# Decay and bonus rows as a bf16 high/low pair, a new split of the offset work between engines, and a single slot per trip for the chunk sums in a chunked WKV kernel

A Trainium2 kernel in Tile, reviewed for correctness before it was run.

## The reference

~~~python
import numpy as np
def setup_inputs():
    batch, seq_len, d_model = (16, 2048, 256)
    return {'w': np.random.randn(d_model).astype(np.float32) * 0.1, 'u': np.random.randn(d_model).astype(np.float32), 'k': np.random.randn(batch, seq_len, d_model).astype(np.float32), 'v': np.random.randn(batch, seq_len, d_model).astype(np.float32)}
def reference(w: np.ndarray, u: np.ndarray, k: np.ndarray, v: np.ndarray) -> np.ndarray:
    batch, seq_len, d_model = k.shape
    output = np.zeros_like(v)
    for b in range(batch):
        aa = np.zeros(d_model, dtype=np.float32)
        bb = np.zeros(d_model, dtype=np.float32)
        pp = np.full(d_model, -1e+38, dtype=np.float32)
        for t in range(seq_len):
            kk = k[b, t, :].copy()
            vv = v[b, t, :].copy()
            ww = u + kk
            qq = np.maximum(pp, ww)
            e1 = np.exp(pp - qq)
            e2 = np.exp(ww - qq)
            output[b, t, :] = (e1 * aa + e2 * vv) / (e1 * bb + e2 + 1e-08)
            ww = pp - w + kk
            qq = np.maximum(ww, kk)
            e1 = np.exp(ww - qq)
            e2 = np.exp(kk - qq)
            aa = e1 * aa + e2 * vv
            bb = e1 * bb + e2
            pp = qq
    return output.astype(np.float32)
import numpy as _np_drawn
_drawn = setup_inputs
def setup_inputs():
    _np_drawn.random.seed(64133007)
    return _drawn()
~~~

## The kernel before

This version passed the check below.

~~~python
from contextlib import ExitStack
import concourse.bass as bass
import concourse.tile as tile
from concourse import bass_utils, mybir
from concourse._compat import with_exitstack
F32 = mybir.dt.float32
F32R = mybir.dt.float32r
BF16 = mybir.dt.bfloat16
ALU = mybir.AluOpType
ACT = mybir.ActivationFunctionType
@with_exitstack
def kernel_body(
    ctx: ExitStack,
    tc: tile.TileContext,
    w: bass.AP,
    u: bass.AP,
    k: bass.AP,
    v: bass.AP,
    out: bass.AP,
):
    nc = tc.nc
    K = tc.keep_in_program_order
    PE, DVE, SC, POOL, SP = nc.tensor, nc.vector, nc.scalar, nc.gpsimd, nc.sync
    B, T, Dm = k.shape
    HS = 64
    TC = 2 * HS
    NST = T // TC
    D = 2 * Dm
    NP = 4 * NST
    RING = 12
    AHEAD = 6
    LAG = 10
    RS = 2.0 ** -20
    CAP = 54.0
    ON_DVE = (0, 1, NST - 1)
    consts = ctx.enter_context(tc.tile_pool(name="consts", bufs=1))
    kpool = ctx.enter_context(tc.tile_pool(name="kpool", bufs=AHEAD))
    vpool = ctx.enter_context(tc.tile_pool(name="vpool", bufs=5))
    vbpool = ctx.enter_context(tc.tile_pool(name="vbpool", bufs=4))
    rpool = ctx.enter_context(tc.tile_pool(name="rpool", bufs=6))
    small = ctx.enter_context(tc.tile_pool(name="small", bufs=2))
    tiny = ctx.enter_context(tc.tile_pool(name="tiny", bufs=1))
    ps = ctx.enter_context(tc.tile_pool(name="ps", bufs=1, space=bass.MemoryType.PSUM))
    kr_of, vr_of, VB = {}, {}, {}
    def v_mode(n):
        return "dma" if n >= LAG and n % 4 == 3 else "dve"
    def rows_of(x, n):
        c, p = divmod(n, 4)
        return x[4 * p:4 * p + 4, c * TC:(c + 1) * TC, :].rearrange("n t d -> t n d")
    def load_k(n, queue=SP):
        kr_of[n] = kpool.tile([128, 4, Dm], F32, tag="kr", name="kr")
        K(queue.dma_start(out=kr_of[n], in_=rows_of(k, n)))
    def load_v(n, queue=SP):
        if v_mode(n) == "dma":
            VB[n] = vbpool.tile([128, 4, Dm], BF16, tag="vb", name="vb")
            K(POOL.dma_start(out=VB[n], in_=rows_of(v, n)))
        else:
            vr_of[n] = vpool.tile([128, 4, Dm], F32, tag="vr", name="vr")
            K(queue.dma_start(out=vr_of[n], in_=rows_of(v, n)))
    def load(n):
        for x, f in ((n - 1, load_v), (n, load_k)) if n < LAG + AHEAD else ((n, load_k), (n, load_v)):
            if x < NP and (f == load_k or v_mode(x) != "dma"):
                f(x)
    def matrix(name, dt):
        return consts.tile([128, 128], dt, tag=name, name=name)
    def fill(ap, value):
        K(DVE.memset(ap.bitcast(F32) if ap.dtype == F32R else ap, value))
    GE, NE = ALU.is_ge, ALU.not_equal
    def select(ap, cmp, fill, base, cm, pattern):
        K(POOL.affine_select(out=ap, in_=ap, pattern=pattern, compare_op=cmp,
                             fill=fill, base=base, channel_multiplier=cm))
    M1, I1, Lx, COf = [matrix(x, F32) for x in ("M1", "I1", "Lx", "COf")]
    wuf = consts.tile([128, 2, Dm], F32, tag="wuf", name="wuf")
    CB_of = [consts.tile([128, 4, 128], BF16, tag=f"CB{j}", name=f"CB{j}") for j in range(2)]
    idle = CB_of[1].rearrange("p b x -> p (b x)")
    OH = consts.tile([128, 56], BF16, tag="OH", name="OH")
    Sel = consts.tile([128, 3, 2, 2, 4, 2], F32, tag="Sel", name="Sel")
    def load_row(eng, r, g0, x):
        K(eng.dma_start(out=wuf.rearrange("(g r) n d -> r g n d", r=32)[r, g0:4], in_=bass.AP(
            tensor=x.tensor, offset=x.offset, ap=[[0, 4 - g0], [0, 2], list(x.ap[0])])))
    K(POOL.memset(wuf[:, 0], 0.0))
    fill(wuf[:, 1], 0.0)
    fill(idle, 0.0)
    fill(M1, -1.0)
    fill(I1, 0.0)
    load_k(0)
    load_row(SC, 0, 0, w)
    load_row(SC, 1, 2, u)
    for n in range(1, AHEAD):
        load_k(n)
        load_v(n - 1)
    K(SC.preload_act_table_set("natural_log_exp_and_others"))
    for q in range(2):
        K(POOL.iota(COf[64 * q:64 * q + 64, :], pattern=[[0, 2], [1, HS]], base=-HS // 2 - q, channel_multiplier=0,
                    allow_small_or_imprecise_dtypes=True))
    select(M1, GE, 0.0, -1, -1, [[1, 128]])
    select(I1, NE, 1.0, 0, -1, [[1, 128]])
    for g in (2, 3):
        select(COf, NE, 1.0, -32 * g - 1, 1, [[0, 128]])
    NLE, NLZ, CO = matrix("NLE", F32R), matrix("NLZ", F32R), matrix("CO", F32R)
    K(DVE.tensor_scalar(NLE, M1, 0.5, None, ALU.add))
    for h in range(2):
        fill(NLE[HS * h:HS * h + HS, HS * (1 - h):HS * (2 - h)], 0.0)
    K(DVE.tensor_tensor(NLZ, NLE, I1, ALU.add))
    K(DVE.tensor_copy(CO, COf))
    fill(Lx, 1.0)
    fill(Sel, 0.0)
    fill(OH, 0.0)
    for h in range(2):
        fill(OH[HS * h:HS * h + HS, 24 + h:25 + h], 1.0)
        fill(OH[HS * h:HS * h + 1, 32 + h:33 + h], 1.0)
    for j, r in ((0, 0), (1, 8), (2, 64)):
        for h in range(2):
            select(Sel[:, j, h], NE, 1.0, -r - h, 1, [[-16, 2], [-2, 4], [-32, 2]])
    select(Lx, GE, 0.0, -1, -1, [[1, 128]])
    for h in range(2):
        select(Lx, NE, 1.0, -(HS * h + HS - 1), 1, [[0, 128]])
    WU = consts.tile([128, D], F32R, tag="WU", name="WU")
    mats = {"OH": OH, "Sel": Sel.rearrange("p a h n c i -> p (a h) n (c i)")}
    def out_matrices(*names):
        if "L" in names:
            for h in range(2):
                fill(Lx[HS * h:HS * h + HS, HS * (1 - h):HS * (2 - h)], 0.0)
        for name in names:
            x, f = I1 if name[0] == "I" else Lx, RS if name[-1] == "N" else 1.0
            mats[name] = matrix(name, BF16)
            K(DVE.tensor_single_scalar(mats[name], x, f, op=ALU.mult))
    EZR = consts.tile([128, 4, RING, 2, D], BF16, tag="EZR", name="EZR")
    KM = {}
    PS = ps.tile([128, 8, D], F32, tag="PS", name="PS")
    DENB, NUMB, MISC = PS[:, 4:6, :], PS[:, 6, :], PS[:, 7, :]
    TURNS = LAG
    def half(n, z):
        j = (2 * n + z) % 3 if n < TURNS else z
        return PS[:, 2 * j:2 * j + 2, :]
    def ez(n):
        return EZR[:, :, n % RING]
    def round_k(n):
        km = consts.tile([128, 4, Dm], F32R, tag=f"km{n % 2}", name="km") if n < 2 else KM[n - 2]
        K(DVE.tensor_copy(km, kr_of.pop(n)))
        KM[n] = km
    def logs(n):
        km = KM[n].rearrange("p (i n) d -> p i (n d)", i=2)
        def rows(q):
            for i in range(2):
                g = 32 * (2 * q + i)
                K(PE.matmul(half(n, q)[:, i, :], CO[g:g + 32, :], WU[g:g + 32, :], start=True, stop=False,
                            tile_position=(g, 0), skip_group_check=True))
        def steps(q):
            for i in range(2):
                K(PE.matmul(half(n, q)[:, i, :], (NLE, NLZ)[q], km[:, i, :], start=False, stop=True,
                            skip_group_check=True))
        rows(0)
        rows(1)
        steps(0)
        steps(1)
    def exps(n):
        if n < TURNS:
            for q in range(2):
                K(SC.activation(ez(n)[:, q], half(n, q), ACT.Exp))
        else:
            K(SC.activation(ez(n)[:, 0:2], PS[:, 0:4, :].rearrange("p (q i) x -> p q i x", q=2), ACT.Exp))
    def cast_v(n):
        mode = v_mode(n)
        if mode == "dma":
            return
        vb = vbpool.tile([128, 4, Dm], BF16, tag="vb", name="vb")
        vr = vr_of.pop(n)
        if mode == "act":
            K(SC.activation(vb, vr, ACT.Copy))
        elif mode == "pool":
            K(POOL.tensor_copy(vb, vr))
        else:
            K(DVE.tensor_copy(vb, vr))
        VB[n] = vb
    def times_v(n):
        vb = VB.pop(n).rearrange("p (i n) d -> p i (n d)", i=2)
        K(DVE.tensor_mul(ez(n)[:, 2:4], ez(n)[:, 0:2], vb.unsqueeze(1).broadcast_to([128, 2, 2, D])))
    st = {}
    A_of = [consts.tile([128, 6, 32], F32, tag=f"A{j}", name=f"A{j}") for j in range(2)]
    LL_of = [consts.tile([128, 2, 32, 3], F32, tag=f"LL{j}", name=f"LL{j}") for j in range(2)]
    F_of, P_of = [[consts.tile([128, 32, 3], F32, tag=f"{x}{j}", name=f"{x}{j}") for j in range(2)] for x in "FP"]
    AB_of = [consts.tile([128, 2, 2, 32], F32, tag=f"AB{j}", name=f"AB{j}") for j in range(2)]
    def state_start():
        fill(CB_of[0], 0.0)
        K(DVE.memset(LL_of[0][:, 0, :, 0:1], -100.0))
        K(DVE.memset(LL_of[1][:, 1, :, 2:3], 0.0))
        for F in F_of:
            K(DVE.memset(F[:, :, 0:1], -1.0e30))
        K(DVE.memset(AB_of[0][:, :, 0, :], 0.0))
    def sums(n):
        c, p = divmod(n, 4)
        t = MISC[:, 0:Dm]
        for o in range(2):
            x = 24 - 16 * o - 2 * p
            for j in range(4):
                q, i = divmod(j, 2)
                K(PE.matmul(t[32 * j:32 * j + 32, :], mats["OH"][:, x:x + 32],
                            ez(n)[:, 2 * q, i, Dm * o:Dm * o + Dm],
                            start=p == 0 and o == 0, stop=p == 3 and o == 1,
                            tile_position=(0, 32 * j), skip_group_check=True))
    def copy_sums(c):
        ts = tiny.tile([128, Dm], F32, tag="ts", name="ts")
        if c == NST - 1:
            K(DVE.tensor_copy(ts, MISC[:, 0:Dm]))
        else:
            K(SC.activation(ts, MISC[:, 0:Dm], ACT.Copy))
        st[c, "ts"] = ts
    def turn(c):
        TS = MISC[:, Dm:Dm + 192].rearrange("p (a n e m) -> p a n e m", a=6, n=2, e=2)
        ts = st.pop((c, "ts"))
        for e in range(2):
            K(PE.matmul(TS[:, :, :, e, :], ts[:, 128 * e:128 * e + 128], mats["Sel"], start=True, stop=True,
                        skip_group_check=True))
        st[c, "TS"] = TS.rearrange("p a n e m -> p a (n e m)")
    def state_logs(c):
        K(SC.activation(LL_of[c % 2][:, :, :, 1:3].rearrange("p a m h -> p a h m"),
                        st[c, "TS"][:, 0:4, :].rearrange("p (a h) x -> p a h x", a=2), ACT.Ln))
    def state_frames(c):
        E = DVE if c in ON_DVE else POOL
        LL, F = LL_of[c % 2], F_of[c % 2]
        for h, x in enumerate((LL_of[(c + 1) % 2][:, 1, :, 2:3], LL[:, 1, :, 1:2])):
            K(E.tensor_tensor(F[:, :, 1 + h:2 + h], x, LL[:, 1, :, 1 + h:2 + h], ALU.add))
    def state_scan(c):
        flat = [x.rearrange("p m s -> p (m s)") for x in (P_of[c % 2], F_of[c % 2], LL_of[c % 2][:, 0])]
        K(DVE.tensor_tensor_scan(*flat, 0.0, ALU.add, ALU.max))
    def state_offsets(c):
        E = DVE if c in ON_DVE else POOL
        A, P, F = [x[c % 2] for x in (A_of, P_of, F_of)]
        out = A.rearrange("p h m -> p m h")
        Q = tiny.tile([128, 32, 2], F32, tag="Q", name="Q")
        K(E.tensor_tensor(Q, P[:, :, 0:2], F[:, :, 1:3], ALU.add))
        K(E.tensor_tensor(out[:, :, 0:2], Q, P[:, :, 1:3], ALU.subtract))
        K(E.tensor_single_scalar(out[:, :, 2:4], Q, CAP, op=ALU.min))
        K(E.tensor_single_scalar(out[:, :, 4:6], P[:, :, 1:3], -1.0, op=ALU.mult))
        K(E.tensor_copy(LL_of[(c + 1) % 2][:, 0, :, 0:1], P[:, :, 2:3]))
    def state_weights(c):
        G = tiny.tile([128, 6, 32], F32, tag="G", name="G")
        K(SC.activation(G, A_of[c % 2], ACT.Exp))
        st[c, "G"] = G
    def state_chain(c):
        G, TS = st[c, "G"], st.pop((c, "TS"))
        AB = AB_of[c % 2]
        tb = tiny.tile([128, 2, 2, 32], F32, tag="tb", name="tb")
        if c:
            x = tiny.tile([128, 2, 32], F32, tag="x", name="x")
            K(DVE.tensor_mul(x, AB[:, :, 0, :], G[:, 0, :].unsqueeze(1).broadcast_to([128, 2, 32])))
        K(DVE.tensor_mul(tb, TS.rearrange("p (a h) x -> p a h x", a=3)[:, 0:3:2],
                         G[:, 4:6, :].unsqueeze(1).broadcast_to([128, 2, 2, 32])))
        K(DVE.tensor_add(AB[:, :, 1, :], x, tb[:, :, 0, :]) if c else DVE.tensor_copy(AB[:, :, 1, :], tb[:, :, 0, :]))
        CB = CB_of[c % 2]
        K(DVE.tensor_mul(bass.AP(tensor=CB.tensor, offset=CB.offset, ap=[list(CB.ap[0]), [64, 2], [32, 2], [129, 4], [4, 8]]),
                         AB.rearrange("p a h (b m) -> p a h b m", b=4),
                         G[:, 2:4, :].rearrange("p h (b m) -> p h b m", b=4).unsqueeze(1).broadcast_to([128, 2, 2, 4, 8])))
        st[c, "tb"] = tb
    def state_next(c):
        G, tb = st.pop((c, "G")), st.pop((c, "tb"))
        AB, nxt = AB_of[c % 2], AB_of[(c + 1) % 2]
        y = tiny.tile([128, 2, 32], F32, tag="y", name="y")
        K(POOL.tensor_mul(y, AB[:, :, 1, :], G[:, 1, :].unsqueeze(1).broadcast_to([128, 2, 32])))
        K(POOL.tensor_add(nxt[:, :, 0, :], y, tb[:, :, 1, :]))
        if 4 * c + 11 < NP:
            load_v(4 * c + 11)
    def turn_back(c):
        t = MISC[:, Dm:Dm + 128]
        for b in range(4):
            K(PE.matmul(t, CB_of[c % 2][:, b, :], mats["Id"], start=b == 0 and c == NST - 1, stop=b == 3,
                        skip_group_check=True))
        st[c, "CT"] = t
    def inject(c):
        cb = small.tile([128, 128], BF16, tag="cb", name="cb")
        K(DVE.tensor_copy(cb, st.pop((c, "CT"))))
        r0 = 4 * c % RING
        for q in range(2):
            for h in range(2):
                r, x = HS * h + HS - 1, 32 * (2 * q + h)
                K(POOL.dma_start(
                    out=EZR[r:r + 1, 2 * q, r0:r0 + 4, :, :].rearrange("o p i (b x) -> o (p i b) x", b=4),
                    in_=cb[x:x + 32, :]))
    RD = {}
    def den(n):
        for m, q in (("L", 0), ("Id", 1)):
            for i in range(2):
                K(PE.matmul(DENB[:, i, :], mats[m], ez(n)[:, q, i, :], start=q == 0, stop=q == 1,
                            skip_group_check=True))
    def recip(n, between=lambda: None):
        rd = rpool.tile([128, 2, D], F32, tag="rd", name="rd")
        for i in (slice(0, 1), slice(1, 2)) if n == NP - 1 else (slice(0, 2),):
            K(SC.activation(rd[:, i, :], DENB[:, i, :], ACT.Ln, scale=RS))
            between()
            K(SC.activation(rd[:, i, :], rd[:, i, :], ACT.Exp, scale=-1.0))
        RD[n] = rd
    def num(n, bank, i):
        for m, q in (("LN", 2), ("IdN", 3)):
            K(PE.matmul(bank, mats[m], ez(n)[:, q, i, :], start=q == 2, stop=q == 3, skip_group_check=True))
    def mult(n, bank, i):
        rd = RD[n]
        K(DVE.tensor_mul(rd[:, i, :], bank, rd[:, i, :]))
    def store(n):
        K(SP.dma_start(out=rows_of(out, n), in_=RD.pop(n).rearrange("p i (n d) -> p (i n) d", n=2)))
    def last_outputs(n, H):
        c, p = divmod(n, 4)
        for i in range(2):
            mult(n, H[:, i, :], i)
            for j, eng in ((0, SP), (1, SC)):
                b = 4 * p + 2 * i + j
                K(eng.dma_start(out=out[b, c * TC:(c + 1) * TC, :], in_=RD[n][:, i, Dm * j:Dm * j + Dm]))
    later = {}
    for c in range(NST):
        s = 4 * c + 3
        plan = [(s + 1, "act" if s + 1 < LAG else "recip", copy_sums), (s + 1, "pe", turn),
                (s + 2, "act", state_logs), (s + 2, "mid", state_frames), (s + 2, "scan", state_scan), (s + 2, "scan", state_offsets),
                (s + 3, "recip", state_weights), (s + 3, "chain", state_chain),
                (s + 4, "nums", turn_back), (s + 4, "mid", inject), (s + 4, "mid", state_next)]
        if c == 0:
            plan = [(s + 1, "act", copy_sums), (s + 1, "pe", turn), (s + 2, "act", state_logs),
                    (s + 2, "chain", state_frames), (s + 2, "chain", state_scan), (s + 2, "chain", state_offsets),
                    (s + 3, "act", state_weights), (s + 3, "chain", state_chain),
                    (s + 4, "logs", turn_back), (s + 4, "logs", inject), (s + 4, "round", state_next)]
        if c == 1:
            plan = [(s + 1, "act", copy_sums), (s + 1, "pe", turn), (s + 2, "act", state_logs),
                    (s + 2, "chain", state_frames), (s + 2, "chain", state_scan), (s + 2, "chain", state_offsets)] + plan[6:]
        if c == NST - 1:
            plan = [(s + 1, "copy", copy_sums), (s + 1, "turn", turn),
                    (s + 1, "post", state_logs), (s + 1, "mid", state_frames), (s + 1, "mid", state_scan), (s + 1, "mid", state_offsets),
                    (s + 2, "post", state_weights), (s + 2, "first", state_chain),
                    (s + 3, "turn", turn_back), (s + 3, "first", inject)]
        for slot, where, f in plan:
            later.setdefault((slot, where), []).append((f, c))
    def small_work(n, where):
        for f, c in later.pop((n, where), []):
            f(c)
    def idle_matmuls(n, bank):
        for _ in range(n):
            K(PE.matmul(bank, idle[:, 0:128], idle, start=True, stop=True, skip_group_check=True))
    idle_matmuls(10, MISC)
    round_k(0)
    K(SC.activation(WU, wuf.rearrange("p n d -> p (n d)"), ACT.Copy))
    logs(0)
    round_k(1)
    cast_v(0)
    for n in range(LAG):
        load(n + AHEAD)
        exps(n)
        if n % 4 == 0 and n:
            sums(n - 1)
        small_work(n, "act")
        small_work(n, "logs")
        logs(n + 1)
        if n % 4:
            sums(n - 1)
        small_work(n, "pe")
        idle_matmuls(2, NUMB)
        times_v(n)
        small_work(n, "chain")
        round_k(n + 2)
        small_work(n, "round")
        cast_v(n + 1)
        if n < 4:
            (state_start, lambda: out_matrices("L"), lambda: out_matrices("IdN", "LN"),
             lambda: out_matrices("Id"))[n]()
    for n in range(LAG, NP):
        q, qp = n - LAG, n - LAG - 1
        load(n + AHEAD)
        if qp >= 0:
            num(qp, NUMB, 0)
        den(q)
        small_work(n, "nums")
        if n % 2 == 0:
            sums(n - 1)
        exps(n)
        small_work(n, "act")
        recip(q, lambda: small_work(n, "recip"))
        if qp >= 0:
            mult(qp, NUMB, 0)
        small_work(n, "mid")
        if n + 2 < NP:
            round_k(n + 2)
        if n + 1 < NP:
            cast_v(n + 1)
        else:
            times_v(n)
        if qp >= 0:
            num(qp, NUMB, 1)
            mult(qp, NUMB, 1)
        small_work(n, "scan")
        if qp >= 0:
            store(qp)
        if n + 1 < NP:
            times_v(n)
            small_work(n, "chain")
            logs(n + 1)
        else:
            den(q + 1)
        if n % 2:
            sums(n - 1)
        small_work(n, "pe")
    sums(NP - 1)
    small_work(NP, "copy")
    late = []
    for n in range(NP, NP + LAG + 1):
        q, qp = n - LAG, n - LAG - 1
        H = PS[:, 2 * (n % 2):2 * (n % 2) + 2, :]
        for i in range(2):
            num(qp, H[:, i, :], i)
        small_work(n, "turn")
        if q < NP:
            recip(q, lambda: small_work(n, "recip"))
        small_work(n, "post")
        if q + 1 < NP:
            den(q + 1)
        small_work(n, "first")
        if qp == NP - 1:
            last_outputs(qp, H)
            break
        late.append((qp, H))
        if n != NP + 1:
            for x, bank in late:
                mult(x, bank, slice(0, 2))
                store(x)
            late = []
        small_work(n, "mid")
    assert not later
_INS = ['w', 'u', 'k', 'v']
_OUTS = [((16, 2048, 256), 'float32')]
def kernel(**inputs):
    import numpy as _np
    import concourse.bacc as _bacc
    import concourse.tile as _tile
    from concourse import mybir as _mybir
    from concourse.bass_utils import run_bass_kernel_spmd as _run
    nc = _bacc.Bacc("TRN2", target_bir_lowering=False, num_devices=1)
    arrays, args = {}, []
    for name in _INS:
        a = _np.ascontiguousarray(inputs[name])
        if a.dtype.kind in "iu":
            a = a.astype(_np.int64)
        arrays[f"in_{name}_dram"] = a
        args.append(nc.dram_tensor(f"in_{name}_dram", a.shape, _mybir.dt.from_np(a.dtype), kind="ExternalInput").ap())
    for i, (shape, dtype) in enumerate(_OUTS):
        dt = _mybir.dt.from_np(_np.dtype(dtype))
        args.append(nc.dram_tensor(f"out_{i}_dram", shape, dt, kind="ExternalOutput").ap())
    with _tile.TileContext(nc) as tc:
        kernel_body(tc, *args)
    r = _run(nc, [arrays], core_ids=[0])
    got = tuple(r.results[0][f"out_{i}_dram"] for i in range(len(_OUTS)))
    return got[0]
~~~

## The change

The change makes the rank-one part of the log matmuls cheaper. `w` is stored twice in each 32-row group, and `u` twice in each of groups 2 and 3, as a bf16 high part and a bf16 remainder, so `CO` and `WU` can be bf16 while keeping close to fp32 accuracy, and `WU` is half as wide and broadcast over the two batches. The last two steps of `state_offsets` go to the Pool engine for all chunks but the final one. In the steady loop `sums(n - 1)` gets one fixed place, after the store and just before the next log matmuls.

~~~diff
--- before.py
+++ after.py
@@ -69,54 +69,60 @@
     def select(ap, cmp, fill, base, cm, pattern):
         K(POOL.affine_select(out=ap, in_=ap, pattern=pattern, compare_op=cmp,
                              fill=fill, base=base, channel_multiplier=cm))
     M1, I1, Lx, COf = [matrix(x, F32) for x in ("M1", "I1", "Lx", "COf")]
-    wuf = consts.tile([128, 2, Dm], F32, tag="wuf", name="wuf")
+    wuf = consts.tile([128, Dm], F32, tag="wuf", name="wuf")
+    WUH = consts.tile([128, Dm], BF16, tag="WUH", name="WUH")
+    Rest4 = consts.tile([128, 4, 2], F32, tag="Rest4", name="Rest4")
+    Rest = consts.tile([128, 1], F32, tag="Rest", name="Rest")
     CB_of = [consts.tile([128, 4, 128], BF16, tag=f"CB{j}", name=f"CB{j}") for j in range(2)]
     idle = CB_of[1].rearrange("p b x -> p (b x)")
     OH = consts.tile([128, 56], BF16, tag="OH", name="OH")
     Sel = consts.tile([128, 3, 2, 2, 4, 2], F32, tag="Sel", name="Sel")
     def load_row(eng, r, g0, x):
-        K(eng.dma_start(out=wuf.rearrange("(g r) n d -> r g n d", r=32)[r, g0:4], in_=bass.AP(
-            tensor=x.tensor, offset=x.offset, ap=[[0, 4 - g0], [0, 2], list(x.ap[0])])))
-    K(POOL.memset(wuf[:, 0], 0.0))
-    fill(wuf[:, 1], 0.0)
+        K(eng.dma_start(out=wuf.rearrange("(j r) d -> r j d", r=16)[r, 2 * g0:8], in_=bass.AP(
+            tensor=x.tensor, offset=x.offset, ap=[[0, 8 - 2 * g0], list(x.ap[0])])))
+    K(POOL.memset(wuf, 0.0))
     fill(idle, 0.0)
     fill(M1, -1.0)
     fill(I1, 0.0)
     load_k(0)
     load_row(SC, 0, 0, w)
-    load_row(SC, 1, 2, u)
-    for n in range(1, AHEAD):
+    load_k(1)
+    load_row(SP, 1, 2, u)
+    load_v(0)
+    for n in range(2, AHEAD):
         load_k(n)
         load_v(n - 1)
     K(SC.preload_act_table_set("natural_log_exp_and_others"))
     for q in range(2):
         K(POOL.iota(COf[64 * q:64 * q + 64, :], pattern=[[0, 2], [1, HS]], base=-HS // 2 - q, channel_multiplier=0,
                     allow_small_or_imprecise_dtypes=True))
     select(M1, GE, 0.0, -1, -1, [[1, 128]])
     select(I1, NE, 1.0, 0, -1, [[1, 128]])
-    for g in (2, 3):
-        select(COf, NE, 1.0, -32 * g - 1, 1, [[0, 128]])
-    NLE, NLZ, CO = matrix("NLE", F32R), matrix("NLZ", F32R), matrix("CO", F32R)
+    for x in (65, 81, 97, 113):
+        select(COf, NE, 1.0, -x, 1, [[0, 128]])
+    NLE, NLZ, CO = matrix("NLE", F32R), matrix("NLZ", F32R), matrix("CO", BF16)
     K(DVE.tensor_scalar(NLE, M1, 0.5, None, ALU.add))
     for h in range(2):
         fill(NLE[HS * h:HS * h + HS, HS * (1 - h):HS * (2 - h)], 0.0)
     K(DVE.tensor_tensor(NLZ, NLE, I1, ALU.add))
     K(DVE.tensor_copy(CO, COf))
+    fill(Rest4, 0.0)
     fill(Lx, 1.0)
     fill(Sel, 0.0)
     fill(OH, 0.0)
     for h in range(2):
         fill(OH[HS * h:HS * h + HS, 24 + h:25 + h], 1.0)
         fill(OH[HS * h:HS * h + 1, 32 + h:33 + h], 1.0)
+    select(Rest4, NE, -1.0, -16, 1, [[-32, 4], [-1, 2]])
     for j, r in ((0, 0), (1, 8), (2, 64)):
         for h in range(2):
             select(Sel[:, j, h], NE, 1.0, -r - h, 1, [[-16, 2], [-2, 4], [-32, 2]])
     select(Lx, GE, 0.0, -1, -1, [[1, 128]])
     for h in range(2):
         select(Lx, NE, 1.0, -(HS * h + HS - 1), 1, [[0, 128]])
-    WU = consts.tile([128, D], F32R, tag="WU", name="WU")
+    WU = consts.tile([128, Dm], BF16, tag="WU", name="WU")
     mats = {"OH": OH, "Sel": Sel.rearrange("p a h n c i -> p (a h) n (c i)")}
     def out_matrices(*names):
         if "L" in names:
             for h in range(2):
@@ -143,9 +149,10 @@
         km = KM[n].rearrange("p (i n) d -> p i (n d)", i=2)
         def rows(q):
             for i in range(2):
                 g = 32 * (2 * q + i)
-                K(PE.matmul(half(n, q)[:, i, :], CO[g:g + 32, :], WU[g:g + 32, :], start=True, stop=False,
+                K(PE.matmul(half(n, q)[:, i, :], CO[g:g + 32, :],
+                            WU[g:g + 32, :].unsqueeze(1).broadcast_to([32, 2, Dm]), start=True, stop=False,
                             tile_position=(g, 0), skip_group_check=True))
         def steps(q):
             for i in range(2):
                 K(PE.matmul(half(n, q)[:, i, :], (NLE, NLZ)[q], km[:, i, :], start=False, stop=True,
@@ -225,16 +232,17 @@
         flat = [x.rearrange("p m s -> p (m s)") for x in (P_of[c % 2], F_of[c % 2], LL_of[c % 2][:, 0])]
         K(DVE.tensor_tensor_scan(*flat, 0.0, ALU.add, ALU.max))
     def state_offsets(c):
         E = DVE if c in ON_DVE else POOL
+        E2 = POOL if c < NST - 1 else DVE
         A, P, F = [x[c % 2] for x in (A_of, P_of, F_of)]
         out = A.rearrange("p h m -> p m h")
         Q = tiny.tile([128, 32, 2], F32, tag="Q", name="Q")
         K(E.tensor_tensor(Q, P[:, :, 0:2], F[:, :, 1:3], ALU.add))
         K(E.tensor_tensor(out[:, :, 0:2], Q, P[:, :, 1:3], ALU.subtract))
         K(E.tensor_single_scalar(out[:, :, 2:4], Q, CAP, op=ALU.min))
-        K(E.tensor_single_scalar(out[:, :, 4:6], P[:, :, 1:3], -1.0, op=ALU.mult))
-        K(E.tensor_copy(LL_of[(c + 1) % 2][:, 0, :, 0:1], P[:, :, 2:3]))
+        K(E2.tensor_single_scalar(out[:, :, 4:6], P[:, :, 1:3], -1.0, op=ALU.mult))
+        K(E2.tensor_copy(LL_of[(c + 1) % 2][:, 0, :, 0:1], P[:, :, 2:3]))
     def state_weights(c):
         G = tiny.tile([128, 6, 32], F32, tag="G", name="G")
         K(SC.activation(G, A_of[c % 2], ACT.Exp))
         st[c, "G"] = G
@@ -333,10 +341,12 @@
     def idle_matmuls(n, bank):
         for _ in range(n):
             K(PE.matmul(bank, idle[:, 0:128], idle, start=True, stop=True, skip_group_check=True))
     idle_matmuls(10, MISC)
+    K(DVE.tensor_reduce(Rest, Rest4.rearrange("p g j -> p (g j)"), mybir.AxisListType.X, ALU.add))
     round_k(0)
-    K(SC.activation(WU, wuf.rearrange("p n d -> p (n d)"), ACT.Copy))
+    K(SC.activation(WUH, wuf, ACT.Copy))
+    K(DVE.scalar_tensor_tensor(WU, WUH, Rest, wuf, ALU.mult, ALU.add))
     logs(0)
     round_k(1)
     cast_v(0)
     for n in range(LAG):
@@ -365,10 +375,8 @@
         if qp >= 0:
             num(qp, NUMB, 0)
         den(q)
         small_work(n, "nums")
-        if n % 2 == 0:
-            sums(n - 1)
         exps(n)
         small_work(n, "act")
         recip(q, lambda: small_work(n, "recip"))
         if qp >= 0:
@@ -385,16 +393,15 @@
             mult(qp, NUMB, 1)
         small_work(n, "scan")
         if qp >= 0:
             store(qp)
+        sums(n - 1)
         if n + 1 < NP:
             times_v(n)
             small_work(n, "chain")
             logs(n + 1)
         else:
             den(q + 1)
-        if n % 2:
-            sums(n - 1)
         small_work(n, "pe")
     sums(NP - 1)
     small_work(NP, "copy")
     late = []
~~~

## The check

The check is the build for the chip, then a run in the instruction-level simulator with its race detector on. The run must end, and the outputs must be finite and agree with the reference within bounds. The ways it can end:

A. it passes
B. a data race: two accesses to the same memory (SBUF, PSUM or DRAM) that nothing orders, a PSUM bank conflict among them
C. a semaphore race: a wait that different increments can meet, or an increment or clear that is not ordered with a wait and can change what the wait sees
D. deadlock or hang: instructions wait on each other for ever, whether the build finds the cycle, the simulator stops, or the run times out
E. NaN or inf turns up in an output or on the way
F. wrong values: finite, but they differ from the reference by more than the check allows
G. a read of memory that was never written or still holds another tile's data, or an access out of bounds
H. the build refuses the kernel: no space, an operand or instruction that the hardware rules do not allow, or a check of the builder such as low-precision accumulation
I. the chip stops the program with an error

## The review, before the run

**Setup, high/low rows.** `wuf` is zeroed by Pool, and the two `load_row` DMAs follow as tracked writes. With `r=16`, `w` lands on partitions 0, 16, ..., 112 and `u` on 65, 81, 97, 113. The `COf` selects put 1.0 on exactly those four `u` rows.

`Rest4` is -1 where p = 16 + 32g + j, so `Rest` is -1 on rows 16 and 17 of each group. `WU = WUH * Rest + wuf` therefore gives the high part on rows 0 and 1, and the remainder on rows 16 and 17. `CO` holds integers from -33 to 31 and ones, all exact in bf16. The remainder's rounding is about 2^-18 of `w`, times at most 33, which is harmless. Safe.

**Build risks.** The moving operand is now `[32, 2, 256]` with a zero step, against a `[128, 512]` output. The element counts agree, but the dimensions do not. `tensor_reduce` is called with positional axis and op. Both look plausible; neither is proved by the old code.

**Prologue order and slots.** `kr` still gets 6 loads and `vr` 5 before the first release. Pool's `select(Rest4)` waits for a DVE fill that needs only earlier Pool selects, so there is no cycle.

**`state_offsets`.** Pool and DVE write disjoint slices of `A`, and Tile orders the exp after both. Safe.

**PSUM bank 7 (`MISC`).** `sums` for tiles 4c..4c+3 accumulates in columns 0:256. `start` is set at p == 0, o == 0, once per quadrant. `turn(c)` uses `start=True` in the same bank, which clears the bank's written bits, so it must follow `sums(4c+3)`. It does: for every chunk but the last, trip 4c+4 issues `sums(n - 1)` before `small_work(n, "pe")`, and for the last `sums(NP - 1)` comes before `turn`. For every chunk but the last, `turn_back(c)` runs without `start` at trip 4c+7, after `sums(4c+4)` at trip 4c+5 has cleared the bits. Still correct.

**`copy_sums`: the place that deserves the least trust.** The plan is unchanged: `(s + 1, "act" if s + 1 < LAG else "recip", copy_sums)` with s = 4c+3. For c = 2..14 the copy runs inside `recip` on trip n = 4c+4.

The old code issued `sums(n - 1)` before `exps(n)` on even trips, so tile 4c+3 was already added. The new code issues it after `store(qp)`, later in the same trip than `recip`. For c = 2 at n = 12, the ACT copy of `MISC[:, 0:Dm]` is traced after `sums(10)` (trip 11) but before `sums(11)`.

Tile honours trace order: the copy gets a RAW on `sums(10)`, and `sums(11)` gets a WAR on the copy. No race is reported, and the copy simply holds three of four tiles. Chunks 0 and 1 are safe because they copy in the first loop after `sums(n - 1)`. The last chunk copies after `sums(NP - 1)`.

**What the missing tile leaves.** Tile p writes rows 16o+2p+h and 8+16o+2p+h of each quadrant. The other tiles add exact zeros to the p = 3 rows. So `ts` is zero on rows 6, 7, 14, 15, 22, 23, 30, 31 of each quadrant, and `Sel`, being one-hot, carries those zeros into `TS`.

`state_logs` takes `ACT.Ln` of them, giving -inf. `state_frames` gives F = -inf and the scan gives P[1:3] = -inf. In `state_offsets`, Q is -inf and `Q - P[:, :, 1:3]` is -inf minus -inf, which is NaN. Also `-P` is +inf, so its exp is inf, and inf times the zero sums is NaN.

The NaN passes through `G`, `AB`, `CB`, `turn_back` and `inject` into `EZR`. The `L` matmul then spreads it over a whole column, since 0 * NaN is NaN. Batches 12 to 15 from chunk 2 on would be NaN. If the simulator's Ln(0) were finite, the result would be wrong values instead.

Chances: A 3%, B 2%, C 1%, D 2%, E 68%, F 12%, G 2%, H 9%, I 1%.
Forecast: E

## The result

The version produced NaN or inf.

~~~text
NonfiniteError: dt.float32@PS_184_set+3840:[[4096, 128], [1, 128]]_acted has 4096 nonfinite elements, 25%
~~~

## The repair

A later version passed the same check. Against the failing version:

~~~diff
--- before.py
+++ after.py
@@ -378,7 +378,6 @@
         small_work(n, "nums")
         exps(n)
         small_work(n, "act")
-        recip(q, lambda: small_work(n, "recip"))
         if qp >= 0:
             mult(qp, NUMB, 0)
         small_work(n, "mid")
@@ -390,11 +389,13 @@
             times_v(n)
         if qp >= 0:
             num(qp, NUMB, 1)
+        sums(n - 1)
+        recip(q, lambda: small_work(n, "recip"))
+        if qp >= 0:
             mult(qp, NUMB, 1)
         small_work(n, "scan")
         if qp >= 0:
             store(qp)
-        sums(n - 1)
         if n + 1 < NP:
             times_v(n)
             small_work(n, "chain")
~~~

## Which parts matter

Each of these was run through the same check:

- only the part of the repair at lines 393 to 393 (from `mult(qp, NUMB, 1)`) of the failing version: produced NaN or inf, as before
- only the part of the repair at lines 397 to 397 (from `sums(n - 1)`) of the failing version: produced NaN or inf, as before
- the repair without its part at lines 381 to 381 (from `recip(q, lambda: small_work(n, "recip"))`) of the failing version: produced NaN or inf, as before
- the repair without its part at lines 397 to 397 (from `sums(n - 1)`) of the failing version: gave wrong values ("output 0 (16, 2048, 256): relative error 2.789e-01 (under 2e-2 is asked for); farthest at (5, 935, 87): 0.07323900610208511 for -3.4240918159484863")

## Why

The fault is the new place of `sums(n - 1)` in the steady loop. It now stands after `store(qp)`, while `copy_sums` still runs earlier in the trip, inside `recip(q, lambda: small_work(n, "recip"))`.

The plan entry is `(s + 1, "act" if s + 1 < LAG else "recip", copy_sums)` with s = 4c + 3. Chunks 0 and 1 copy at trips 4 and 8, in the first loop, where `sums(n - 1)` comes first. Chunk 15 copies after `sums(NP - 1)`. Chunks 2 to 14 copy inside `recip`.

For c = 2, the `sums` of tiles 8, 9 and 10 are issued in trips 9, 10 and 11. In trip 12 the copy reads `MISC[:, 0:Dm]` first, and `sums(11)` is issued after it. Tile orders the accesses as the code issues them, so there is no race. The copy just holds three tiles out of four.

The rows of tile p = 3 were set to exact zeros by the `start` matmuls, and only zeros were added to them since. `Sel` is one-hot, so `turn` carries those zeros into `TS`. At trip 13, `state_logs` takes `ACT.Ln` of them.

The message fits this in offset, shape and count. `PS` has 8 * 512 = 4096 elements per partition, and 3840 = 7 * 512 + 256 is `MISC` from column `Dm`. The 128 columns are `TS[:, 0:4, :]`, the operand of the Ln. `turn_back` uses the same columns, but `inject` reads them with a DVE copy, and no activation does. In `TS`, tile p = 3 owns 2 of every 8 columns, so 32 of 128. Over 128 partitions that is 4096 elements, or 25%.

The repair issues one `sums(n - 1)` and then `recip`, both after `num(qp, NUMB, 1)`. The copy then sees all four tiles, which is a real cure. The part runs show that its pieces belong together:

- With only the insertion at 393, the first `recip` at 381 still pops `copy_sums` before any `sums` of that trip. NaN or inf as before.
- The repair with 381 left in place fails the same way.
- With only the removal at 397, the steady loop issues no `sums` at all, and still more rows stay zero.
- With 397 left in place, the copy is in time and the values are finite, but each tile that the steady loop sums is summed twice. Tile p = 0 restarts with `start`, and tile p = 3 is copied after its first sum. Only p = 1 and p = 2 are doubled. The farthest error, (5, 935, 87), lies in batch 5, which is p = 1, and in chunk 7. That agrees.

That `mult(qp, NUMB, 0)` and the "mid" work now come before `recip` was not tried by itself, and nothing in the code makes correctness depend on it. The high/low rows, `Rest`, the broadcast `WU`, `E2` and the load order are untouched by the repair and passed with it.

A smaller repair would put the single `sums(n - 1)` directly before `exps(n)`, where the earlier version had it on even trips (not run). The message names no chunk. That chunk 2 trips the check comes from counting the code. The run also does not say whether the values were -inf, and it stopped before showing how far they spread.

## On a chip

The harm would be real on a chip, because the copy is ordered before the last `sums` by the code itself, and the carried state of batches 12 to 15 would lack its sums for chunks 2 to 14. The Trainium skill's page on ScalarE activation tables says a zero input gets a special result of the function but gives no value for Ln, so whether the chip would show infinities or only wrong numbers is not settled.

## The review in hindsight

The review named the cause and the right letter. The deciding step was to put the unchanged plan entry beside the moved line and count a trip: at n = 12 the copy "is traced after `sums(10)` (trip 11) but before `sums(11)`". It saw that ordered accesses would give no race report, which argued against B.

It then followed the p = 3 zeros through `Sel` to `ACT.Ln`. The simulator stopped exactly there, and the 25% is that quarter. The later chain, from NaN in `state_offsets` to the outputs of batches 12 to 15, was not reached by the run and stays unconfirmed. The places it called safe, such as the high/low rows and the split in `state_offsets`, are unchanged in the version that passed.

## What to carry to other kernels

When a producer call is moved within a loop body, list every consumer, including those run through a schedule table or a callback passed to another function, and check its place on a concrete trip for each variant of the schedule (here chunks 0, 1 and 15 copy in other places than chunks 2 to 14). Tile orders conflicting accesses as the code issues them, so no race is reported for a consumer placed too early, which here reads an incomplete accumulation. When the call is moved back, remove the old one as well: the run that kept both gave finite but wrong values.
